# A change to a kernel

A Trainium2 kernel in raw Bass. Each change is traced through the code before it is run; then its result is given, and at the end why.

## The inputs

From the reference program:

~~~python
D_MODEL = 1024
BATCH = 1
SEQ = 256
DEPTH = 2
N_A = DEPTH // 2
N_B = DEPTH - N_A
Q_BLOCK = 128
RMS_EPS = 1e-6
FOX_HEADS = 16
FOX_HEAD_DIM = D_MODEL // FOX_HEADS
FOX_WIDTH = FOX_HEADS * FOX_HEAD_DIM
MLA_HEADS = 16
MLA_NOPE = 64
MLA_ROPE = 32
MLA_V = 64
KV_RANK = 4 * MLA_V
Q_RANK = 12 * MLA_V
ROPE_THETA = 10000.0
D_FF = ((8 * D_MODEL // 3 + 255) // 256) * 256
DEPTH_2 = 1
CHUNK = 64
N_MEM = 256
EPS = 1e-6
SB_HEADS = 8
SB_HEAD_DIM = 64
SB_WIDTH = SB_HEADS * SB_HEAD_DIM
SB_Q_BLOCK = 128
GDN_HEADS = 4
GDN_HEAD_DIM = 128
GDN_WIDTH = GDN_HEADS * GDN_HEAD_DIM
CONV_WIDTH = 4
X_HEADS = 4
X_HEAD_DIM = D_MODEL // X_HEADS
PEER_HEADS = 8
PEER_KEYS = 128
PEER_EXPERTS = PEER_KEYS * PEER_KEYS
PEER_TOPK = 16
PEER_QDIM = 256
PEER_TOKEN_BLOCK = 128
IN_SPLIT_SIZES = (SB_WIDTH, SB_WIDTH, SB_WIDTH, GDN_WIDTH, GDN_WIDTH, GDN_WIDTH, GDN_WIDTH,
                  GDN_HEADS, GDN_HEADS, D_MODEL, D_MODEL)
_drawn_inputs = setup_inputs
def setup_inputs(seed=0):
    out = dict(first_inputs(seed))
    for name, value in second_inputs(seed + 1).items():
        if name != "x":
            out[name + "_2"] = value
    return out
def setup_inputs(seed=0):
    import zlib
    import numpy as np
    out = dict(_drawn_inputs(seed))
    spreads = {}
    factors = {'kv_norm': 4.293,
     'ckv_norm': 3.917,
     'cq_norm': 5.163,
     'gdn_norm_g_2': 4.373,
     'g_cross_2': 6.994,
     'g_mem_2': 6.084,
     'g_final_2': 8.03,
     'g_peer_2': 8.0}
    for name, (base, spread) in spreads.items():
        noise = np.random.default_rng([zlib.crc32(name.encode()), seed]).standard_normal(out[name].shape)
        drawn = base * np.exp(spread * noise) if base else spread * noise
        out[name] = __import__('jax').numpy.asarray(drawn.astype(out[name].dtype))
    for name, factor in factors.items():
        out[name] = (out[name] * factor).astype(out[name].dtype)
    return out
~~~

## The kernel

This version passes the check below. Parts that the changes do not touch are left out, as marked.

~~~python
from contextlib import ExitStack, contextmanager
import numpy as np
import concourse.bass as bass
from concourse import mybir
F32, F32R, U32, I32 = mybir.dt.float32, mybir.dt.float32r, mybir.dt.uint32, mybir.dt.int32
ALU, ACT = mybir.AluOpType, mybir.ActivationFunctionType
AX = mybir.AxisListType.X
ds = bass.ds
P = 128
NT = 2
S = NT * P
D = 1024
KC = D // P
# ... lines 14 to 18 left out
PAIRS = 8
# ... lines 20 to 68 left out
class Tally:
# ... lines 70 to 72 left out
    def add(self, sem, n=1):
        if self.i is None:
            self.base[sem] = self.base.get(sem, 0) + n
        else:
            self.local[sem] = self.local.get(sem, 0) + n
# ... lines 78 to 81 left out
    def next(self, sem, n=1):
        self.add(sem, n)
        return self.due(sem)
    @contextmanager
    def loop(self, label, n):
        key = f"{self.name}:{label}"
        self.per = self.per_iter.get(key, {})
        with self.eng.Fori(0, n) as i:
            self.i = i
            yield i
        found = {s.name: k for s, k in self.local.items()}
        self.per_iter[key] = found
        for s, k in self.local.items():
            self.base[s] = self.base.get(s, 0) + n * k
        self.local, self.i, self.per = {}, None, {}
def program(nc, a, out, per_iter):
    with ExitStack() as ctx:
        def sb(name, shape, dt=F32):
            return ctx.enter_context(nc.sbuf_tensor(name, shape, dt))
        sems = {}
        def sem(name):
            if name not in sems:
                sems[name] = ctx.enter_context(nc.semaphore(name))
            return sems[name]
# ... lines 106 to 113 left out
        ps = ctx.enter_context(nc.psum_tensor("ps", [P, 8, 512], F32))
        CT = sb("CT", [P, NCONST])
        SLOT, SLOTR = zip(*(twin(f"SLOT{s}", [P, 4096]) for s in range(4)))
        H = sb("H", [P, NT, D])
        XS = sb("XS", [P, NT, D])
        XT, XTR = twin("XT", [P, KC, S])
        XT2, XT2R = twin("XT2", [P, KC, S])
        V = sb("V", [P, NT, D])
        OT, OTR = twin("OT", [P, KC, S])
        ROWG = sb("ROWG", [P, D])
        GCOL = sb("GCOL", [P, P])
        WF, WFR = twin("WF", [P, KC, 16])
        SS = sb("SS", [P, 16])
        RS = sb("RS", [P, 16])
        BF = sb("BF", [P, 16])
        SM = sb("SM", [P, 64])
        def const(name, rows=P):
            o, w = _COLS[name]
            return CT[0:rows, o:o + w]
        IDENT = const("ident")
        def arena(off, *shape, parts=P):
            n = int(np.prod(shape))
            v = AR[0:parts, off:off + n]
            assert off + n <= 18200, (off, n)
            if len(shape) == 1:
                return v
            names = "abcde"[:len(shape)]
            return v.rearrange(f"p ({' '.join(names)}) -> p {' '.join(names)}", **{m: k for m, k in zip(names, shape)})
        def halves(off, *shape):
            return view(ARH[:, off:off + int(np.prod(shape))], *shape)
        def view(x, *shape):
            names = "abcde"[:len(shape)]
            return x.rearrange(f"p ({' '.join(names)}) -> p {' '.join(names)}", **{m: k for m, k in zip(names, shape)})
        QT = arena(0, 2, S)
        KT = arena(512, 2, S)
        LG = arena(1024, 2, 512)
# ... lines 150 to 159 stand in the diff
        WPAD = arena(10592, KC, 96)
        KVA = arena(11360, NT, 768)
        CKT = arena(12896, 2, S)
# ... lines 163 to 166 left out
        WGU = halves(0, 2, 2, 2, KC, P)
# ... lines 168 to 218 left out
        POSI = sb("POSI", [P, S], I32)
        full = {r: [sem(f"full_{r}{b}") for b in range(8)] for r in "va"}
        free = {r: [sem(f"free_{r}{b}") for b in range(8)] for r in "va"}
# ... lines 222 to 227 stand in the diff
            shape = list(x.shape)
            names = "abc"[:len(shape) - 1]
            lhs = " ".join(names[:-1]) + f" ({names[-1]} o)"
            return x.rearrange(f"p {lhs} -> p {' '.join(names)} o", o=1).to_broadcast(shape + [n])
        def outer(x, n):
            return x.rearrange("p (o m) -> p o m", o=1).to_broadcast([x.shape[0], n, x.shape[1]])
        def hd(X, t, h):
            return X[:, t, h * P:(h + 1) * P]
# ... lines 236 to 243 left out
        def rows(w, c0, c1):
            return w[:, c0:c1].rearrange("(k p) n -> p k n", p=P)
        x_in, mem_in = a["x"][0].rearrange("(t p) d -> p t d", p=P), a["mem_2"][0].rearrange("(t p) d -> p t d", p=P)
        fw = a["fox_w_in"][0]
# ... lines 248 to 256 left out
        GAINS = [(n_, flat_rows(a[src])) for n_, src in (
# ... lines 258 to 261 left out
        def _(sp):
            T = Tally(sp, "sp", per_iter)
            def fill(s, *pairs, arrival=here):
                sp.wait_ge(used[s], T.due(used[s]))
                for dst, src in pairs:
                    sp.dma_start(dst, src).then_inc(arrival[s], 16)
                T.add(used[s])
            def slot(s, *shape):
                return view(SLOT[s][:, 0:int(np.prod(shape))], *shape)
            def row_gain(src):
                sp.wait_ge(sem("rowg_used"), T.due(sem("rowg_used")))
                sp.dma_start(ROWG[:], src.to_broadcast([P, D])).then_inc(sem("rowg_here"), 16)
                T.add(sem("rowg_used"))
            def qk(q_src, k_src):
                fill(0, (slot(0, q_src.shape[1], q_src.shape[2]), q_src))
                fill(1, (slot(1, k_src.shape[1], k_src.shape[2]), k_src))
            def dyn(w, off, n=P):
                return w[:, ds(off, n)].rearrange("(k p) n -> p k n", p=P)
# ... lines 280 to 290 left out
            sp.dma_start(IDENT, a["consts"][:, 0:P]).then_inc(sem("ident_here"), 16)
            sp.dma_start(H[:], x_in).then_inc(sem("x_here"), 16)
            for name, src in GAINS:
                r0 = g_at[name]
                sp.dma_start(SLOT[0][r0:r0 + src.shape[0], 0:P], src).then_inc(here[0], 16)
            T.add(used[0])
            sp.dma_start(WF[:], rows(fw, 3072, 3088)).then_inc(sem("wf_here"), 16)
            sp.dma_start(BF[:], a["fox_b_f"].to_broadcast([P, 16])).then_inc(sem("wf_here"), 16)
# ... lines 299 to 312 stand in the diff
            fill(1, (slot(1, 4, QR), w_dq[:, 0:4, :]))
            fill(2, (slot(2, 4, QR), w_dq[:, 4:8, :]))
            fill(3, (slot(3, 2, D), w_uv))
            qk(rows(w_uq, 0, 192), w_uk[:, :, 0:P])
            with T.loop("mla", PAIRS - 1) as i:
                qk(dyn(w_uq, i * 192 + 192, 192), w_uk[:, :, ds(i * P + P, P)])
# ... lines 319 to 328 left out
            sp.wait_ge(used[0], T.due(used[0]))
            fill(0, (slot(0, KC, 8), rows(w_in, 3584, 3592)))
            for k_, name in enumerate(("gdn_a_log_2", "gdn_dt_bias_2")):
                sp.dma_start(GSM[:, 4 * k_:4 * k_ + 4], a[name].to_broadcast([P, 4])).then_inc(sem("gsm_here"), 16)
            sp.dma_start(GDNG, a["gdn_norm_g_2"].rearrange("o d -> d o")).then_inc(sem("gsm_here"), 16)
# ... lines 334 to 339 left out
            sp.wait_ge(sem("merged_ready"), 1)
            sp.dma_start(MEM, mem_in).then_inc(sem("mem_here"), 16)
# ... lines 342 to 350 left out
            sp.wait_ge(used[1], T.due(used[1]))
# ... lines 352 to 356 left out
            for t in range(NT):
                sp.wait_ge(sem("result"), t + 1)
                sp.dma_start(y[:, t, :], H[:, t, :]).then_inc(sem("out_done"), 16)
            sp.wait_ge(sem("out_done"), 16 * NT)
        @block.tensor
        def _(pe):
            T = Tally(pe, "pe", per_iter)
            pending = []
            def first(ins):
                if pending:
                    ins.then_inc(pending.pop(0), 1)
            def take(*banks):
                for b in banks:
                    pe.wait_ge(free["v"][b], T.due(free["v"][b]))
                    pe.wait_ge(free["a"][b], T.due(free["a"][b]))
            evacuated = take
            def release(s):
                pending.append(used[s])
            def flush():
                for _ in range(len(pending)):
                    take(7)
                    first(pe.matmul(ps[:, 7, 0:1], const("zero"), CT[:, 0:1], start=True, stop=True))
            def group(outp, pairs):
                pairs = list(pairs)
                for n_, (l, r) in enumerate(pairs):
                    m = pe.matmul(outp, l, r, start=(n_ == 0), stop=(n_ == len(pairs) - 1))
                    if n_ < len(pairs) - 1:
                        first(m)
                return m
            def tr(outp, src):
                return pe.transpose(outp, src, IDENT)
            def slot(s, *shape):
                return view(SLOT[s][:, 0:int(np.prod(shape))], *shape)
# ... lines 390 to 411 left out
            def norm_t(reader="v"):
                turned(H, KC, reader=reader)
                evacuated(0, 1, 2, 3)
            def cols(X, t, k):
                return X[:, k, t * P:(t + 1) * P]
            def row_tile(s, banks, X, n=512, reader="v"):
                pe.wait_ge(here[s], T.next(here[s], 16))
                w = slot(s, KC, n)
                for t in range(NT):
                    take(banks[t])
# ... lines 422 to 427 stand in the diff
                    row_tile(2 + c, (2 * c, 2 * c + 1), X)
            def out_begin(ready):
                pe.wait_ge(here[2], T.next(here[2], 16))
                for t in range(NT):
                    take(6 + t)
                    for k in range(ready):
                        first(pe.matmul(ps[:, 6 + t, :], cols(OT, t, k), slot(2, KC, 512)[:, k, :], start=(k == 0), stop=False))
            def out_end(ready, bank):
                evacuated(bank)
                for t in range(NT):
                    for k in range(ready, KC):
                        m = pe.matmul(ps[:, 6 + t, :], cols(OT, t, k), slot(2, KC, 512)[:, k, :], start=False, stop=(k == KC - 1))
                    m.then_inc(full["v"][6 + t], 1)
                    T.add(free["v"][6 + t])
                release(2)
                row_tile(3, (2, 3), OT)
            def qk_part(s_):
                if s_ == 0:
                    take(0)
                pe.wait_ge(here[s_], T.next(here[s_], 16))
# ... lines 448 to 455 left out
            def flip(hh):
                pe.wait_ge(sem("probs_ready"), T.next(sem("probs_ready")))
                take(3 + hh)
                for n_ in range(3):
                    m = tr(ps[:, 3 + hh, n_ * P:(n_ + 1) * P], PR[:, hh, n_ * P:(n_ + 1) * P])
                    if n_ < 2:
                        first(m)
                m.then_inc(full["a"][3 + hh], 1)
                T.add(free["a"][3 + hh])
            def mix_values(i, hh):
                evacuated(3 + hh)
                if hh == 0:
                    take(5)
                v0, v1 = (V[:, kt, ds((i * 2 + hh) * 64, 64)] for kt in range(2))
                group(ps[:, 5, hh * 64:hh * 64 + 64], [(PT[:, hh, 0:P], v0)])
                m = group(ps[:, 5, P + hh * 64:P + hh * 64 + 64], [(PT[:, hh, P:2 * P], v0), (PT[:, hh, 2 * P:3 * P], v1)])
                if hh == 1:
                    m.then_inc(full["v"][5], 1)
                    T.add(free["v"][5])
            def turn():
                evacuated(5)
                take(2)
                for t in range(NT):
                    m = tr(ps[:, 2, t * P:(t + 1) * P], ON[:, t, :])
                m.then_inc(full["a"][2], 1)
                T.add(free["a"][2])
            def attend(i, turn_before=True):
                flip(0)
                flip(1)
                mix_values(i, 0)
                if turn_before:
                    turn()
                mix_values(i, 1)
            def thirds(l, r):
                return [(l(0), r(0)), (l(0), r(1)), (l(1), r(0))]
            def ffn(l):
# ... lines 492 to 494 left out
                pe.wait_ge(sem("xh_ready"), T.next(sem("xh_ready")))
# ... lines 496 to 523 left out
                pending.append(sem("dn_used1"))
# ... lines 525 to 527 left out
            T.add(free["a"][2])
            pe.wait_ge(here[0], T.next(here[0], 16 * len(GAINS)))
            take(0)
# ... lines 531 to 544 stand in the diff
            group(ps[:, 4, 0:16], [(const("upto"), LF[:, 0, :])])
            m = group(ps[:, 4, 16:32], [(const("upto"), LF[:, 1, :]), (const("ones"), LF[:, 0, :])])
            m.then_inc(full["v"][4], 1)
            T.add(free["v"][4])
            evacuated(4)
            take(5)
            for t in range(NT):
# ... lines 552 to 566 stand in the diff
                    take(1 + hh)
# ... lines 568 to 591 stand in the diff
            take(4)
            group(ps[0:96, 4, 0:S], ((WPAD[:, k, :], XT2[:, k, :]) for k in range(KC))).then_inc(full["a"][4], 1)
            T.add(free["a"][4])
            pe.wait_ge(here[0], T.next(here[0], 16))
            for t in range(NT):
                take(t)
                group(ps[:, t, 0:KVR], ((cols(XT2, t, k), slot(0, KC, 288)[:, k, 0:KVR]) for k in range(KC))).then_inc(full["a"][t], 1)
                T.add(free["a"][t])
            release(0)
            pe.wait_ge(here[1], T.next(here[1], 16))
            pe.wait_ge(here[2], T.next(here[2], 16))
# ... lines 603 to 617 left out
            pe.wait_ge(here[3], T.next(here[3], 16))
            for c in range(2):
                for t in range(NT):
                    b = (4, 5)[t]
                    take(b)
                    group(ps[:, b, :], ((cols(CKT, t, k), slot(3, 2, D)[:, k, 512 * c:512 * c + 512]) for k in range(2))).then_inc(full["v"][b], 1)
# ... lines 624 to 627 left out
            def mla_proj():
                pe.wait_ge(here[0], T.next(here[0], 16))
# ... lines 630 to 635 left out
                pe.wait_ge(here[1], T.next(here[1], 16))
# ... lines 637 to 682 left out
            def sb_sums():
                for hh in range(2):
# ... lines 685 to 690 left out
                    group(o_[:, S:3 * P], [(const("from_"), k_[:, S:3 * P])]).then_inc(full["v"][3 + hh], 1)
                    T.add(free["v"][3 + hh])
            def sb_mix(i):
                take(5)
                for hh in range(2):
                    pe.wait_ge(sem("probs_ready"), T.next(sem("probs_ready")))
# ... lines 697 to 904 left out
                pe.wait_ge(sem("probs_ready"), T.next(sem("probs_ready")))
# ... lines 906 to 999 left out
            pending.append(sem("co_used"))
            tile_turned(1, (1, 2))
            tile_query(1, (1, 2), 7)
            def query(q):
                if q == 0:
                    pe.wait_ge(here[0], T.next(here[0], 16))
                take(4 + q)
                group(ps[:, 4 + q, 0:S], ((PW[:, q, k, :], XT[:, k, :]) for k in range(KC))).then_inc(full["a"][4 + q], 1)
                T.add(free["a"][4 + q])
            def match():
                release(0)
                pe.wait_ge(here[1], T.next(here[1], 16))
# ... lines 1012 to 1044 left out
            for t in range(NT):
                for g in range(4):
                    mix_v(t, g)
                for b in (2 * t, 2 * t + 1):
                    pe.matmul(ps[:, b, 0:1], const("zero"), XT[:, 0, 0:1], start=False, stop=True).then_inc(full["v"][b], 1)
                    T.add(free["v"][b])
        @block.scalar
        def _(act):
# ... lines 1053 to 1055 left out
            def signal(name):
                spare.append(len(spare) % 64)
                act.copy(ASCR[:, spare[-1]:spare[-1] + 1], CT[:, 0:1]).then_inc(sem(name) if isinstance(name, str) else name, 1)
# ... lines 1059 to 1065 left out
            def probs(blocks):
                act.wait_ge(sem("max_ready"), T.next(sem("max_ready")))
                for n_, (dst, src) in blocks:
                    m = act.activation(dst, src, ACT.Exp, bias=SM[:, n_:n_ + 1], accum_out=SM[:, 8 + n_:9 + n_])
                m.then_inc(sem("probs_ready"), 1)
            def two_probs():
                for hh in range(2):
                    probs([(4 * hh + t, (PR[:, hh, c], LG[:, hh, c])) for t, c in enumerate((slice(0, P), slice(P, 3 * P)))])
            def turned_probs():
                for hh in range(2):
                    act.wait_ge(full["a"][3 + hh], T.next(full["a"][3 + hh]))
                    act.copy(PT[:, hh, 0:384], ps[:, 3 + hh, 0:384]).then_inc(free["a"][3 + hh], 1)
            def ot_copy(i, b=2):
                act.wait_ge(full["a"][b], T.next(full["a"][b]))
                act.copy(OT[:, ds(i, 1), :].rearrange("p o s -> p (o s)"), ps[:, b, 0:S]).then_inc(free["a"][b], 1)
            def qk_copy(scale):
                act.wait_ge(full["a"][0], T.next(full["a"][0]))
                act.mul(QT[:, 0, :], ps[:, 0, 0:S], scale)
                act.copy(KT[:, 0, :], ps[:, 0, S:2 * S]).then_inc(free["a"][0], 1)
            def high_gu(b):
                act.wait_ge(raw_here[b], T.next(raw_here[b], 32))
                act.copy(WGU[:, b, 0].rearrange("p g k n -> p (g k n)"), SLOT[b][:, 0:2 * KC * P]).then_inc(sem("high_ready"), 1)
            def high_dn(b):
                act.wait_ge(raw_here[2 + b], T.next(raw_here[2 + b], 16))
                act.wait_ge(sem(f"dn_used{b}"), T.due(sem(f"dn_used{b}")))
                act.copy(WDN[:, b, 0, :], SLOT[2 + b][:, 0:D]).then_inc(sem("high_ready"), 1)
# ... lines 1092 to 1095 left out
            def high_norm(dst, name):
                for g in range(4):
                    act.wait_ge(full["a"][g], T.next(full["a"][g]))
                    for k in (2 * g, 2 * g + 1):
                        m = act.activation(dst[:, k, :], ps[:, g, k % 2 * S:k % 2 * S + S], ACT.Copy, scale=gcol(name, k, 1))
                    m.then_inc(sem("norm_high"), 1)
# ... lines 1102 to 1114 left out
                for b in range(2):
                    gated(b)
            root()
# ... lines 1118 to 1123 stand in the diff
                act.wait_ge(full["a"][0], T.next(full["a"][0]))
                act.copy(QT[64:80, 0, :], IDENT[64:80, ds(h + 64, 1)].to_broadcast([16, S]))
                act.copy(QT[0:16, 1, :], IDENT[0:16, ds(h + 1, 1)].to_broadcast([16, S]))
                act.mul(QT[0:64, 0, :], ps[0:64, 0, 0:S], 0.125)
                act.mul(QT[64:P, 1, :], ps[64:P, 0, 0:S], 0.125).then_inc(free["a"][0], 1)
# ... lines 1129 to 1148 stand in the diff
            act.dma_start(WPAD[:, :, 64:96], rows(a["w_kv_a"], 256, 288)).then_inc(sem("wpad_here"), 16)
            act.wait_ge(sem("angle_ready"), T.next(sem("angle_ready")))
            act.activation(COS[0:96, 0, :], ANG[0:96, 0, :], ACT.Sin)
            act.activation(SIN[0:96, 0, :], ANG[0:96, 1, :], ACT.Sin).then_inc(sem("sin_ready"), 1)
            act.wait_ge(full["a"][4], T.next(full["a"][4]))
            act.copy(KRT[0:96, :], ps[0:96, 4, 0:S]).then_inc(free["a"][4], 1)
            for t in range(NT):
                act.wait_ge(full["a"][t], T.next(full["a"][t]))
                act.copy(KVA[:, t, 0:KVR], ps[:, t, 0:KVR]).then_inc(free["a"][t], 1)
# ... lines 1158 to 1160 left out
            for t in range(NT):
                for c in range(2):
                    b = (2, 3, 6, 7)[2 * t + c]
                    act.wait_ge(full["a"][b], T.next(full["a"][b]))
                    act.copy(KVA[:, t, 384 * c:384 * c + 384], ps[:, b, 0:384]).then_inc(free["a"][b], 1)
            signal("kva_ready")
            root()
            def mla_copy():
                act.wait_ge(full["a"][0], T.next(full["a"][0]))
                act.copy(QRAW[0:96, :, :], view(ps[0:96, 0, :], 2, S)).then_inc(free["a"][0], 1)
                act.wait_ge(full["a"][6], T.next(full["a"][6]))
                act.copy(KT[0:64, :, :], view(ps[0:64, 6, :], 2, S)).then_inc(free["a"][6], 1)
# ... lines 1173 to 1195 left out
            def sb_probs():
                for hh in range(2):
                    act.wait_ge(sem("expo_ready"), T.next(sem("expo_ready")))
                    act.activation(PR[:, hh, 0:384], LG[:, hh, 0:384], ACT.Exp).then_inc(sem("probs_ready"), 1)
# ... lines 1200 to 1217 left out
            for n_, b in enumerate((0, 7, 2, 3, 4, 5)):
                act.wait_ge(full["a"][b], T.next(full["a"][b]))
                act.copy(PRE[:, 2 * n_:2 * n_ + 2, CONV - 1:], view(ps[:, b, :], 2, S)).then_inc(free["a"][b], 1)
# ... lines 1221 to 1242 left out
            for t in range(NT):
                act.wait_ge(full["a"][4 + t], T.next(full["a"][4 + t]))
                act.copy(AT[:, t, :], ps[:, 4 + t, :]).then_inc(free["a"][4 + t], 1)
            signal("at_ready")
            gate_out(3, 1)
            for t in range(NT):
                act.wait_ge(full["a"][6 + t], T.next(full["a"][6 + t]))
                act.copy(QKT[:, t, :], ps[:, 6 + t, :]).then_inc(free["a"][6 + t], 1)
            for lev in range(1, 6):
                for t in range(NT):
                    act.wait_ge(full["a"][t], T.next(full["a"][t]))
                    act.copy(PP[:, t, :], ps[:, t, :]).then_inc(free["a"][t], 1)
# ... lines 1255 to 1257 left out
            for t in range(NT):
                act.wait_ge(full["a"][2 + t], T.next(full["a"][2 + t]))
                act.copy(WT[:, t, :], ps[:, 2 + t, :]).then_inc(free["a"][2 + t], 1)
# ... lines 1261 to 1265 left out
            def cross_copy():
# ... lines 1267 to 1269 left out
                act.copy(KT[:], view(ps[:, 6, :], 2, S)).then_inc(free["a"][6], 1)
            def cross_turned():
                act.wait_ge(full["a"][3], T.next(full["a"][3]))
                act.copy(PT[:, 0, :], ps[:, 3, :]).then_inc(free["a"][3], 1)
            def cross_out(i):
                act.wait_ge(full["a"][5], T.next(full["a"][5]))
                act.copy(OT[:, ds(i * 2, 2), :], view(ps[:, 5, :], 2, S)).then_inc(free["a"][5], 1)
# ... lines 1277 to 1294 left out
            def query_copy(q):
                act.wait_ge(full["a"][4 + q], T.next(full["a"][4 + q]))
                act.copy(QP[:, q, :], ps[:, 4 + q, 0:S]).then_inc(free["a"][4 + q], 1)
# ... lines 1298 to 1303 left out
            def diagonals(t, g):
                act.wait_ge(sem("av_ready"), T.next(sem("av_ready")))
                for j in range(4 * g, 4 * g + 4):
                    act.activation(DIAG[:, j, :], IDENT, ACT.Copy, scale=AV[:, t, j:j + 1]).then_inc(sem("diag_ready"), 1)
# ... lines 1308 to 1313 left out
            for t in range(NT):
                root_of(t)
                for q in range(2):
                    act.wait_ge(full["a"][4 + q], T.next(full["a"][4 + q]))
                    act.copy(QP[:, q, t * P:(t + 1) * P], ps[:, 4 + q, 0:P]).then_inc(free["a"][4 + q], 1)
# ... lines 1319 to 1326 left out
            weigh(1, between=lambda: root_of(0))
            root_of(1)
        @block.gpsimd
        def _(pool):
            T = Tally(pool, "pool", per_iter)
            pool.memset(QT[64:P, 0, :], 0.0)
# ... lines 1333 to 1338 stand in the diff
                for j in range(RING):
                    if j == LATE and first:
                        pool.wait_ge(sem("co_used"), 1)
                    pool.wait_ge(ring_used[j], T.next(ring_used[j]))
                    pool.indirect_dma_start(PAIR[j], None, pairs, bass.IndirectOffsetOnAxis(IX[:, t, j:j + 1], 0)).then_inc(gathered[j], 16)
# ... lines 1344 to 1347 left out
        def _(dve):
            T = Tally(dve, "dve", per_iter)
            chain = sem("dve_chain")
            TT, TS, STT = dve.tensor_tensor, dve.tensor_scalar, dve.scalar_tensor_tensor
            def settled(*banks):
                for b in banks:
                    dve.wait_ge(free["v"][b], T.due(free["v"][b]))
# ... lines 1355 to 1381 left out
            def gained(X, name, n_chunks, banks=(0, 1, 2, 3), X2=None, name2=None):
                for g in range(n_chunks // 2):
                    b = banks[g % len(banks)]
                    dve.wait_ge(full["v"][b], T.next(full["v"][b]))
                    src = view(ps[:, b, :], 2, S)
                    if X2 is not None:
                        TT(X2[:, 2 * g:2 * g + 2, :], src, inner(gcol(name2, 2 * g, 2), S), ALU.mult)
                    TT(X[:, 2 * g:2 * g + 2, :], src, inner(gcol(name, 2 * g, 2), S), ALU.mult).then_inc(free["v"][b], 1)
                    T.add(free["v"][b])
            def norm(name, X=None, X2=None, name2=None, src=None, squared=True):
                scaled(H if src is None else src, D, squared).then_inc(sem("xs_ready"), 1)
# ... lines 1393 to 1400 left out
            def residual(banks_of=lambda c, t: 2 * c + t, order=None):
                for c in range(2):
                    for t in range(NT):
# ... lines 1404 to 1408 left out
                        settled(b)
# ... lines 1410 to 1412 left out
            def neg_max(hh):
                link_before = [(0, slice(0, P)), (1, slice(P, 3 * P))]
                for t, c in link_before:
# ... lines 1416 to 1426 stand in the diff
                        m = TS(ON[:, t, hh * 64:hh * 64 + 64], ps[:, 5, t * P + hh * 64:t * P + hh * 64 + 64],
                               SM[:, 16 + 4 * hh + t:17 + 4 * hh + t], None, ALU.mult)
                m.then_inc(free["v"][5], 1)
                T.add(free["v"][5])
            def low(out_, x, high):
                return TT(out_, x, high.bitcast(F32), ALU.subtract)
# ... lines 1433 to 1436 left out
            def low_dn(b):
                dve.wait_ge(sem("high_ready"), T.next(sem("high_ready")))
                low(WDN[:, b, 1, :], SLOT[2 + b][:, 0:D], WDN[:, b, 0, :]).then_inc(used[2 + b], 1)
                signal(f"dn_split{b}")
            def gated(b):
# ... lines 1442 to 1446 left out
                low(HT[:, b, 1, :], SG[:, b, :], HT[:, b, 0, :]).then_inc(free["v"][4 + b], 1)
                T.add(free["v"][4 + b])
            def low_norm(dst, high, name):
                for g in range(4):
                    dve.wait_ge(sem("norm_high"), T.next(sem("norm_high")))
                    for k in (2 * g, 2 * g + 1):
                        m = STT(dst[:, k, :], ps[:, g, k % 2 * S:k % 2 * S + S], gcol(name, k, 1), high[:, k, :].bitcast(F32), ALU.mult, ALU.subtract)
                    m.then_inc(free["v"][g], 1)
                    T.add(free["v"][g])
                    settled(g)
                spare.append(34 + len(spare) % 24)
                return dve.tensor_copy(SM[:, spare[-1]:spare[-1] + 1], SM[:, 33:34])
# ... lines 1459 to 1462 left out
            def ffn(l):
                scaled(H, D, squared=True).then_inc(sem("xs_ready"), 1)
                low_norm(XH[:, 1], XH[:, 0], f"ffn{l}").then_inc(sem("xh_ready"), 1)
# ... lines 1466 to 1483 left out
            dve.wait_ge(sem("ident_here"), T.next(sem("ident_here"), 16))
            scaled(H, D).then_inc(sem("xs_ready"), 1)
            dve.wait_ge(full["v"][0], T.next(full["v"][0]))
# ... lines 1487 to 1498 stand in the diff
            dve.wait_ge(chain, T.next(chain))
            signal("logf_ready")
            dve.wait_ge(full["v"][4], T.next(full["v"][4]))
            dve.tensor_copy(CQ[:], view(ps[:, 4, 0:32], NT, 16)).then_inc(free["v"][4], 1)
            T.add(free["v"][4])
            dve.wait_ge(full["v"][5], T.next(full["v"][5]))
            TS(CUMT[:], ps[0:16, 5, 0:S], -1.0, None, ALU.mult).then_inc(free["v"][5], 1)
# ... lines 1506 to 1511 stand in the diff
                    dve.wait_ge(full["v"][1 + hh], T.next(full["v"][1 + hh]))
                    STT(LG[:, hh, 0:P], ps[:, 1 + hh, 0:P], CQ[:, 0, ds(i * 2 + hh, 1)], CAUSAL[:, P:2 * P], ALU.add, ALU.add)
                    STT(LG[:, hh, P:3 * P], ps[:, 1 + hh, P:3 * P], CQ[:, 1, ds(i * 2 + hh, 1)], CAUSAL, ALU.add, ALU.add).then_inc(free["v"][1 + hh], 1)
# ... lines 1515 to 1527 stand in the diff
            signal("wpad_here")
            norm("attn1", X2=XT2, name2="kv")
            dve.wait_ge(sem("pos_here"), T.next(sem("pos_here"), 16))
            R96 = slice(0, 96)
# ... lines 1532 to 1537 left out
            for n_, quarter in ((0, 0.25), (1, 0.0)):
                x, k = ANG[R96, n_, :], posf
                TS(k, ang, 1.0 / TWO_PI, quarter, ALU.mult, ALU.add).then_inc(chain, 1)
# ... lines 1541 to 1543 left out
                TS(k, k, MAGIC, None, ALU.subtract).then_inc(chain, 1)
# ... lines 1545 to 1551 left out
                TS(x, x, quarter * TWO_PI, 3.1415925, ALU.add, ALU.min).then_inc(chain, 1)
# ... lines 1553 to 1629 left out
            def sb_tail():
# ... lines 1631 to 1637 left out
                dve.tensor_copy(ON[:], view(ps[:, 5, 0:S], 2, P)).then_inc(free["v"][5], 1)
# ... lines 1639 to 1646 left out
            T.add(sem("probs_ready"), 8)
# ... lines 1648 to 1823 left out
                dve.tensor_reduce(SM[:, 0:2], view(LG[:, 0, :], 2, S), AX, ALU.max, negate=True).then_inc(sem("max_ready"), 1)
            def cross_tail():
                dve.wait_ge(sem("probs_ready"), T.next(sem("probs_ready")))
# ... lines 1827 to 1879 left out
            def route(t, ready=False):
# ... lines 1881 to 1909 left out
                TT(view(CAND[:, t, :], 16, 16), inner(TV[:, t, 0, :], 16), outer(TV[:, t, 1, :], 16), ALU.add).then_inc(chain, 1)
# ... lines 1911 to 1958 left out
            def finish(t):
# ... lines 1960 to 1972 left out
                TS(RS[:, t:t + 1], SS[:, 2:3], 1.0 / D, EPS, ALU.mult, ALU.add).then_inc(chain, 1)
# ... lines 1974 to 1987 left out
            with T.loop("peer", PH - 1) as i:
                for t in range(NT):
                    unit(t)
                    route(t)
            unit(0)
# ... lines 1993 to 2007 stand in the diff
    "pe:ffn1": dict(gu_split0=1, free_v4=1, gu_split1=1, free_v5=1, dn_split0=1, dn_split1=1),
    "pe:sb": dict(free_v1=1, free_v2=1, slot_here0=16, slot_here1=16, free_a0=1, keep_ready=2, free_v3=1, free_v4=1, free_a6=1,
        probs_ready=2, free_v5=1),
# ... lines 2011 to 2024 stand in the diff
    "dve:ffn1": dict(silu_ready=2, dve_chain=4, free_v4=1, high_ready=4, free_v5=1),
    "dve:sb": dict(full_v1=1, free_v1=1, full_v2=1, free_v2=1, ln_ready=2, dve_chain=2, full_v3=1, free_v3=1, full_v4=1,
        free_v4=1, full_v5=1, free_v5=1),
    "dve:cross": dict(full_v1=1, free_v1=1, probs_ready=1, dve_chain=1, full_v4=1, free_v4=1),
    "dve:peer": dict(gathered0=32, gathered1=32, gathered2=32, gathered3=32, gate_exp=2, dve_chain=32, gathered4=32, gathered5=32,
# ... lines 2030 to 2055 left out
~~~

## The check

Each version is built for the chip and then run in the instruction-level simulator with its race detector on. The run must end, and the outputs must be finite and agree with the reference within bounds. A version can fail by a data race, a semaphore race, a deadlock, NaN or inf, wrong values, a read of memory that it has not written, or a refusal by the build. The simulator fills memory that was never written with NaN and refuses most reads of bytes that still belong to an earlier tile.

## Change 1, to the kernel above

~~~diff
--- before.py
+++ after.py
@@ -150,10 +150,14 @@
         PR = arena(2048, 2, 512)
         PT = arena(3072, 2, 512)
         ON = arena(4096, 2, 128)
-        LF = arena(8704, NT, 16)
-        LF2 = arena(8736, NT, 16)
-        CQ = arena(8768, NT, 16)
-        CUMT = arena(8800, S, parts=16)
+        XHL = (XTR, XT2R)
+        WFH, WFL = halves(8704, KC, 16), WFR[:]
+        HIGH = [halves(4608, 2, KC, P), halves(6656, 2, KC, P), halves(9216, KC, 512), halves(13312, KC, 512)]
+        OTHL = (OTR, view(SLOTR[0][:, 2048:4096], KC, S))
+        LF = arena(8832, NT, 16)
+        LF2 = arena(8864, NT, 16)
+        CQ = arena(8896, NT, 16)
+        CUMT = arena(8928, S, parts=16)
         QRAW = arena(9056, 2, S)
         COS = arena(9568, 2, S)
         SIN = arena(10080, 2, S)
@@ -222,6 +226,8 @@
         here = [sem(f"slot_here{s}") for s in range(4)]
         used = [sem(f"slot_used{s}") for s in range(4)]
         raw_here = [sem(f"raw_here{s}") for s in range(4)]
+        split = [sem("pair_split"), sem("pair_split"), sem("split2"), sem("split3")]
+        weight_high = sem("weight_high")
         ring_used = [sem(f"ring_used{j}") for j in range(RING)]
         gathered = [sem(f"gathered{j}") for j in range(RING)]
         def inner(x, n):
@@ -299,14 +305,18 @@
             fill(2, (slot(2, KC, 512), rows(fw, 2048, 2560)))
             sp.dma_start(CT[:, P:], a["consts"][:, P:]).then_inc(sem("const_here"), 16)
             fill(3, (slot(3, KC, 512), rows(fw, 2560, 3072)))
+            def pair(i):
+                w = slot(i % 2, 2, KC, P)
+                fill(i % 2, (w[:, 0], rows(fw, i * P, i * P + P)), (w[:, 1], rows(fw, D + i * P, D + i * P + P)))
+            pair(0)
+            pair(1)
             sp.wait_ge(sem("cumt_ready"), 1)
             sp.wait_ge(sem("pads_ready"), 1)
             sp.dma_start(KT[64:80, 0, :], CUMT).then_inc(sem("negcum_here"), 16)
             sp.dma_start(KT[0:16, 1, :], CUMT).then_inc(sem("negcum_here"), 16)
-            qk(rows(fw, 0, P), rows(fw, D, D + P))
-            with T.loop("fox", PAIRS - 1) as i:
-                qk(dyn(fw, i * P + P), dyn(fw, i * P + (D + P)))
             two_tiles(a["fox_w_o"][0])
+            for i in range(2, PAIRS):
+                pair(i)
             ffn(0)
             fill(0, (slot(0, KC, 288), rows(a["w_kv_a"], 0, 288)))
             sp.dma_start(POSI[0:96, :], a["positions"].to_broadcast([96, S])).then_inc(sem("pos_here"), 16)
@@ -422,6 +432,23 @@
                     group(ps[:, banks[t], 0:n], ((cols(X, t, k), w[:, k, :]) for k in range(KC))).then_inc(full[reader][banks[t]], 1)
                     T.add(free[reader][banks[t]])
                 release(s)
+            def parted(s, n=1, loads=1):
+                T.add(here[s], 16 * loads)
+                pe.wait_ge(split[s], T.next(split[s], n))
+            def low_of(s, *shape):
+                return view(SLOTR[s][:, 0:int(np.prod(shape))], *shape)
+            def tile_thirds(X, t, s, ks):
+                w = (HIGH[s], low_of(s, KC, 512))
+                return sum((thirds(lambda h: cols(X[h], t, k), lambda h: w[h][:, k, :]) for k in ks), [])
+            def row_thirds(s, banks, X, n, between=None):
+                parted(s, n)
+                for t in range(NT):
+                    take(banks[t])
+                    group(ps[:, banks[t], :], tile_thirds(X, t, s, range(KC))).then_inc(full["v"][banks[t]], 1)
+                    T.add(free["v"][banks[t]])
+                    if t == 0 and between:
+                        between()
+                release(s)
             def out_proj(X, bank):
                 evacuated(bank)
                 for c in range(2):
@@ -531,14 +558,20 @@
             tr(ps[:, 0, 0:P], SLOT[0][:, 0:P]).then_inc(full["v"][0], 1)
             T.add(free["v"][0])
             release(0)
-            norm_t()
+            norm_t("a")
             pe.wait_ge(sem("wf_here"), T.next(sem("wf_here"), 32))
             take(4)
-            for t in range(NT):
-                m = group(ps[:, 4, 16 * t:16 * t + 16], ((cols(XT, t, k), WF[:, k, :]) for k in range(KC)))
-            m.then_inc(full["v"][4], 1)
+            pe.wait_ge(sem("xh_ready"), T.next(sem("xh_ready")))
+            group(ps[0:16, 4, 0:S], sum((thirds(lambda h: (WFH, WFL)[h][:, k, :], lambda h: XHL[h][:, k, :]) for k in range(KC)), [])).then_inc(full["v"][4], 1)
             T.add(free["v"][4])
-            row_tile(2, (0, 1), XT)
+            def logits_back():
+                evacuated(4)
+                take(5)
+                for t in range(NT):
+                    m = pe.transpose(ps[:, 5, 16 * t:16 * t + 16], CUMT[:, t * P:(t + 1) * P], IDENT[0:16, 0:16])
+                m.then_inc(full["v"][5], 1)
+                T.add(free["v"][5])
+            row_thirds(2, (0, 1), XHL, 4, between=logits_back)
             pe.wait_ge(sem("logf_ready"), T.next(sem("logf_ready")))
             pe.wait_ge(sem("const_here"), T.next(sem("const_here"), 16))
             take(4)
@@ -552,15 +585,31 @@
                 m = tr(ps[0:16, 5, t * P:(t + 1) * P], CQ[:, t, :])
             m.then_inc(full["v"][5], 1)
             T.add(free["v"][5])
-            row_tile(3, (2, 3), XT)
+            row_thirds(3, (2, 3), XHL, 4)
             evacuated(2, 3)
-            def fox_proj():
+            def fox_proj(i):
+                p = i % 2
+                parted(p, loads=2)
+                w = (HIGH[p], low_of(p, 2, KC, P))
                 for s_, b in ((0, 0), (1, 6)):
                     take(b)
-                    pe.wait_ge(here[s_], T.next(here[s_], 16))
-                    group(ps[:, b, 0:S], ((slot(s_, KC, P)[:, k, :], XT[:, k, :]) for k in range(KC))).then_inc(full["a"][b], 1)
+                    group(ps[:, b, 0:S], sum((thirds(lambda h: w[h][:, s_, k, :], lambda h: XHL[h][:, k, :]) for k in range(KC)), [])).then_inc(full["a"][b], 1)
                     T.add(free["a"][b])
-                    release(s_)
+                release(p)
+            def fox_turn():
+                evacuated(5)
+                take(7)
+                for t in range(NT):
+                    m = tr(ps[:, 7, t * P:(t + 1) * P], ON[:, t, :])
+                m.then_inc(full["a"][7], 1)
+                T.add(free["v"][7])
+            def fox_attend(i):
+                flip(0)
+                flip(1)
+                mix_values(i, 0)
+                if i:
+                    fox_turn()
+                mix_values(i, 1)
             def fox_scores():
                 evacuated(0, 6)
                 for hh in range(2):
@@ -568,24 +617,29 @@
                     first(pe.matmul(ps[:, 1 + hh, 0:P], QT[:, hh, 0:P], KT[:, hh, 0:P], start=True, stop=True))
                     pe.matmul(ps[:, 1 + hh, P:3 * P], QT[:, hh, P:S], KT[:, hh, :], start=True, stop=True).then_inc(full["v"][1 + hh], 1)
                     T.add(free["v"][1 + hh])
-            fox_proj()
+            fox_proj(0)
             pe.wait_ge(sem("negcum_here"), T.next(sem("negcum_here"), 32))
-            flush()
-            assert not pending
+            for i in range(PAIRS - 1):
+                fox_scores()
+                fox_proj(i + 1)
+                fox_attend(i)
             fox_scores()
-            fox_proj()
-            attend(0, turn_before=False)
-            assert not pending
-            with T.loop("fox", PAIRS - 2) as i:
-                fox_scores()
-                fox_proj()
-                attend(i + 1)
-                assert not pending
-            fox_scores()
-            out_begin(PAIRS - 2)
-            attend(PAIRS - 1)
-            turn()
-            out_end(PAIRS - 2, 2)
+            parted(2, 4)
+            for t, b in ((0, 6), (1, 0)):
+                take(b)
+                for n_, (l_, r_) in enumerate(tile_thirds(OTHL, t, 2, range(PAIRS - 2))):
+                    first(pe.matmul(ps[:, b, :], l_, r_, start=(n_ == 0), stop=False))
+            fox_attend(PAIRS - 1)
+            fox_turn()
+            evacuated(7)
+            for t, b in ((0, 6), (1, 0)):
+                pairs = tile_thirds(OTHL, t, 2, range(PAIRS - 2, KC))
+                for n_, (l_, r_) in enumerate(pairs):
+                    m = pe.matmul(ps[:, b, :], l_, r_, start=False, stop=(n_ == len(pairs) - 1))
+                m.then_inc(full["v"][b], 1)
+                T.add(free["v"][b])
+            release(2)
+            row_thirds(3, (2, 3), OTHL, 4)
             ffn(0)
             norm_t()
             pe.wait_ge(sem("wpad_here"), T.next(sem("wpad_here"), 17))
@@ -1118,6 +1172,9 @@
             act.wait_ge(sem("ident_here"), T.next(sem("ident_here"), 16))
             for credit in (free["a"][3], free["a"][5], free["a"][2], *ring_used):
                 signal(credit)
+            act.wait_ge(sem("wf_here"), 32)
+            act.copy(WFH, WF[:]).then_inc(sem("norm_high"), 1)
+            high_norm(XHL[0], "attn0")
             act.wait_ge(sem("absz_ready"), T.next(sem("absz_ready")))
             softplus_part(LF2[:]).then_inc(sem("ln_ready"), 1)
             def fox_copy(h):
@@ -1129,20 +1186,19 @@
                 act.wait_ge(full["a"][6], T.next(full["a"][6]))
                 act.copy(KT[0:64, 0, :], ps[0:64, 6, 0:S])
                 act.copy(KT[64:P, 1, :], ps[64:P, 6, 0:S]).then_inc(free["a"][6], 1)
+            def fox_turned(i):
+                act.wait_ge(full["a"][7], T.next(full["a"][7]))
+                act.copy(OTHL[0][:, i, :], ps[:, 7, 0:S]).then_inc(sem("ot_high"), 1)
             act.wait_ge(sem("pads_ready"), 1)
             fox_copy(0)
-            two_probs()
-            fox_copy(2)
-            turned_probs()
-            with T.loop("fox", PAIRS - 2) as i:
+            for i in range(PAIRS):
                 two_probs()
-                fox_copy(i * 2 + 4)
+                if i < PAIRS - 1:
+                    fox_copy(2 * i + 2)
                 turned_probs()
-                ot_copy(i)
-            two_probs()
-            turned_probs()
-            ot_copy(PAIRS - 2)
-            ot_copy(PAIRS - 1)
+                if i:
+                    fox_turned(i - 1)
+            fox_turned(PAIRS - 1)
             ffn(0)
             root()
             act.wait_ge(sem("wpad_here"), 1)
@@ -1333,6 +1389,27 @@
             pool.memset(QT[0:64, 1, :], 0.0)
             pool.memset(KT[64:P, 0, :], 0.0)
             pool.memset(KT[0:64, 1, :], 0.0).then_inc(sem("pads_ready"), 1)
+            def quarter(s, g, low=False):
+                if g == 0:
+                    pool.wait_ge(here[s], T.next(here[s], 16))
+                ks = slice(2 * g, 2 * g + 2)
+                raw = view(SLOT[s][:], KC, 512)[:, ks, :]
+                if not low:
+                    pool.tensor_copy(HIGH[s][:, ks, :], raw).then_inc(weight_high, 1)
+                    return
+                pool.tensor_copy(HIGH[s][:, ks, :], raw).then_inc(sem("pool_high"), 1)
+                pool.wait_ge(sem("pool_high"), T.next(sem("pool_high")))
+                pool.tensor_tensor(view(SLOTR[s][:], KC, 512)[:, ks, :], raw, HIGH[s][:, ks, :].bitcast(F32), ALU.subtract).then_inc(split[s], 1)
+            T.add(here[0], 16 * len(GAINS))
+            pool.wait_ge(sem("pads_ready"), 1)
+            for s in (2, 3):
+                for g in range(4):
+                    quarter(s, g)
+            for n_ in range(PAIRS):
+                p = n_ % 2
+                pool.wait_ge(here[p], T.next(here[p], 32))
+                pool.tensor_copy(HIGH[p], view(SLOT[p][:, 0:2 * KC * P], 2, KC, P)).then_inc(weight_high, 1)
+                quarter(2 + n_ // 4, n_ % 4, low=True)
             pairs = a["peer_uv"]
             def gather(t, first=False):
                 pool.wait_ge(sem("expert_ready"), T.next(sem("expert_ready")))
@@ -1416,11 +1493,13 @@
                     m = dve.tensor_reduce(SM[:, 4 * hh + t:4 * hh + t + 1], LG[:, hh, c], AX, ALU.max, negate=True)
                 m.then_inc(sem("max_ready"), 1)
             CAUSAL = const("causal")
-            def attend_tail(i):
+            def attend_tail(i, between=None):
                 for hh in range(2):
                     dve.wait_ge(sem("probs_ready"), T.next(sem("probs_ready")))
                 dve.reciprocal(SM[:, 16:24], SM[:, 8:16]).then_inc(chain, 1)
                 dve.wait_ge(chain, T.next(chain))
+                if between:
+                    between()
                 dve.wait_ge(full["v"][5], T.next(full["v"][5]))
                 for hh in range(2):
                     for t in range(NT):
@@ -1487,12 +1566,29 @@
             dve.tensor_copy(GCOL[:], ps[:, 0, 0:P]).then_inc(free["v"][0], 1)
             T.add(free["v"][0])
             settled(0)
-            gained(XT, "attn0", KC)
+            def low_quarters(s):
+                for g in range(4):
+                    ks = slice(2 * g, 2 * g + 2)
+                    dve.wait_ge(weight_high, T.next(weight_high))
+                    low(view(SLOTR[s][:], KC, 512)[:, ks, :], view(SLOT[s][:], KC, 512)[:, ks, :], HIGH[s][:, ks, :]).then_inc(split[s], 1)
+            def low_pair(i):
+                p = i % 2
+                dve.wait_ge(weight_high, T.next(weight_high))
+                low(view(SLOTR[p][:, 0:2 * KC * P], 2, KC, P), view(SLOT[p][:, 0:2 * KC * P], 2, KC, P), HIGH[p]).then_inc(split[p], 1)
             dve.wait_ge(sem("wf_here"), T.next(sem("wf_here"), 32))
+            dve.wait_ge(sem("norm_high"), T.next(sem("norm_high")))
+            low(WFL, WF[:], WFH).then_inc(chain, 1)
+            dve.wait_ge(chain, T.next(chain))
+            low_norm(XHL[1], XHL[0], "attn0").then_inc(sem("xh_ready"), 1)
+            low_quarters(2)
             dve.wait_ge(full["v"][4], T.next(full["v"][4]))
-            TT(LF[:], view(ps[:, 4, 0:32], NT, 16), outer(BF[:], NT), ALU.add).then_inc(free["v"][4], 1)
+            dve.tensor_copy(CUMT[:], ps[0:16, 4, 0:S]).then_inc(free["v"][4], 1)
             T.add(free["v"][4])
-            settled(4)
+            low_quarters(3)
+            dve.wait_ge(full["v"][5], T.next(full["v"][5]))
+            TT(LF[:], view(ps[:, 5, 0:32], NT, 16), outer(BF[:], NT), ALU.add).then_inc(free["v"][5], 1)
+            T.add(free["v"][5])
+            settled(5)
             absolute(LF2[:], LF[:]).then_inc(sem("absz_ready"), 1)
             dve.wait_ge(sem("ln_ready"), T.next(sem("ln_ready")))
             STT(LF[:], LF[:], 0.0, LF2[:], ALU.min, ALU.subtract).then_inc(chain, 1)
@@ -1506,6 +1602,8 @@
             T.add(free["v"][5])
             settled(5)
             signal("cumt_ready")
+            low_pair(0)
+            low_pair(1)
             values(lambda c, t: 2 * c + t)
             def fox_scores(i):
                 for hh in range(2):
@@ -1515,13 +1613,18 @@
                     T.add(free["v"][1 + hh])
                     settled(1 + hh)
                     neg_max(hh)
-            with T.loop("fox", PAIRS - 1) as i:
+            def turned_low(i):
+                dve.wait_ge(sem("ot_high"), T.next(sem("ot_high")))
+                TT(OTHL[1][:, i, :], ps[:, 7, 0:S], OTHL[0][:, i, :].bitcast(F32), ALU.subtract).then_inc(free["v"][7], 1)
+                T.add(free["v"][7])
+            for i in range(PAIRS):
                 fox_scores(i)
-                attend_tail(i)
-            fox_scores(PAIRS - 1)
-            attend_tail(PAIRS - 1)
+                attend_tail(i, between=(lambda: low_pair(i + 2)) if i + 2 < PAIRS else None)
+                if i:
+                    turned_low(i - 1)
+            turned_low(PAIRS - 1)
             first_gu()
-            residual(lambda c, t: (6, 2)[c] + t)
+            residual(lambda c, t: ((6, 0), (2, 3))[c][t])
             ffn(0)
             dve.memset(WPAD[:], 0.0).then_inc(chain, 1)
             dve.wait_ge(chain, T.next(chain))
@@ -1993,15 +2096,12 @@
             unit(1, between=lambda: finish(0))
             finish(1)
 PER_ITER = {
-    "sp:fox": dict(slot_used0=1, slot_used1=1),
     "sp:ffn0": dict(slot_used0=1, slot_used1=1, slot_used2=1, slot_used3=1),
     "sp:mla": dict(slot_used0=1, slot_used1=1),
     "sp:ffn1": dict(slot_used0=1, slot_used1=1, slot_used2=1, slot_used3=1),
     "sp:sb": dict(slot_used0=1, slot_used1=1),
     "sp:cross": dict(slot_used0=1, slot_used1=1),
     "sp:route": dict(slot_used0=1, slot_used1=1),
-    "pe:fox": dict(free_v1=1, free_v2=1, slot_here0=16, free_a0=1, slot_here1=16, free_a6=1, probs_ready=2, free_a3=1, free_a4=1,
-        free_a2=1, free_v5=1),
     "pe:ffn0": dict(gu_split0=1, free_v4=1, gu_split1=1, free_v5=1, dn_split0=1, dn_split1=1),
     "pe:mla": dict(free_v1=1, free_v2=1, slot_here0=16, free_a0=1, slot_here1=16, free_a6=1, free_v7=1, probs_ready=2, free_a3=1,
         free_a4=1, free_a2=1, free_v5=1),
@@ -2011,14 +2111,12 @@
     "pe:cross": dict(free_v1=1, slot_here0=16, free_a0=1, slot_here1=16, free_a6=1, probs_ready=1, free_a3=1, free_a5=1,
         free_v4=1),
     "pe:peer": dict(slot_here0=16, free_a4=1, diag_ready=32, free_a5=1, slot_here1=16, free_v7=1),
-    "act:fox": dict(max_ready=2, full_a0=1, full_a6=1, full_a3=1, full_a4=1, full_a2=1),
     "act:ffn0": dict(full_a4=1, raw_here0=32, full_a5=1, raw_here1=32, raw_here2=16, dn_used0=1, raw_here3=16, dn_used1=1),
     "act:mla": dict(max_ready=2, full_a0=1, full_a6=1, full_a3=1, full_a4=1, full_a2=1),
     "act:ffn1": dict(full_a4=1, raw_here0=32, full_a5=1, raw_here1=32, raw_here2=16, dn_used0=1, raw_here3=16, dn_used1=1),
     "act:sb": dict(absz_ready=2, act_chain=2, full_a0=1, expo_ready=2, full_a6=1),
     "act:cross": dict(max_ready=1, full_a0=1, full_a6=1, full_a3=1, full_a5=1),
     "act:peer": dict(full_a4=1, dots_ready=8, av_ready=8, full_a5=1, best_ready=2),
-    "dve:fox": dict(full_v1=1, free_v1=1, full_v2=1, free_v2=1, probs_ready=2, dve_chain=1, full_v5=1, free_v5=1),
     "dve:ffn0": dict(silu_ready=2, dve_chain=4, free_v4=1, high_ready=4, free_v5=1),
     "dve:mla": dict(full_v1=1, free_v1=1, full_v2=1, free_v2=1, full_v7=1, dve_chain=2, free_v7=1, probs_ready=2, full_v5=1,
         free_v5=1),
~~~

### Trace

1. Hunks in order:
- Arena: `WFH` 8704..8832, `HIGH[0]` 4608..6656, `HIGH[1]` 6656..8704, `HIGH[2]` 9216..13312, `HIGH[3]` 13312..17408. `LF`, `LF2`, `CQ`, `CUMT` move to 8832..9184. `OTHL[1]` is the upper half of `SLOTR[0]`.
- Semaphores: `split` (slots 0 and 1 share `pair_split`) and `weight_high`.
- SP: `pair(i)` puts two DMAs in one slot; `two_tiles` moves before pairs 2..7.
- PE helpers: `parted`, `tile_thirds`, `row_thirds`.
- PE start: `norm_t("a")`, transposed gate logits, `logits_back` in bank 5.
- PE fox: unrolled; `fox_turn` uses bank 7 instead of bank 2; output partials use banks 6 and 0.
- ACT: `WFH` copy, `high_norm`, `fox_turned`.
- Pool: `quarter` and pair rounding.
- DVE: `low_quarters`, `low_pair`, `turned_low`, new residual banks.
- Tables: fox entries removed.

2. Arena. `CUMT` ends at 9184, below `HIGH[2]` at 9216. `HIGH[3]` ends at 17408, below 18200. `CUMT` crosses `QRAW` at 9056, but `QRAW` belongs to the later MLA stage. `OTHL[1]` occupies columns 2048..4095 of slot 0; pairs use columns 0..2047, and `high_gu` also reads only `0:2 * KC * P`, 2048 columns. These overlays close.

3. WF split. ACT waits `wf_here` 32 and copies `WF` to `WFH`, making `norm_high` 1. DVE waits 1 and overwrites `WF` in place through `WFL`, then waits on `chain`. `low_norm` waits `norm_high` 2..5, and each group ends in `settled(g)`, so `xh_ready` follows the low writes. The body of `turned` is left out; `high_norm` and `low_norm` already pair with `full["a"]` and `free["v"]` in the FFN. Does ACT read `GCOL` too early? The DVE copy of `GCOL` frees bank 0, and DVE's own `settled(0)` follows; the take for bank 0 inside `turned` is in the left-out lines, so nothing is claimed from it.

4. Gate logits. PE writes `ps[0:16,4,0:S]`; DVE copies it into `CUMT` and raises `free_v4`. `logits_back` does `evacuated(4)`, takes 5, and transposes two [16,128] slices to [128,16]. DVE waits `full_v5` before building `LF`. The later rewrite of `CUMT` waits for the next `full_v5`, after those transposes. Ordered.

5. Is there a cycle among Pool, SP, DVE and PE? Pool gives `weight_high` 1..8 for slots 2 and 3, then 9 for pair 0, then waits for `w_o` in slot 2. SP needs `used[2]`, which pops at the first matmul of the two-pair cumulative group, and `cumt_ready`. Neither needs `low_pair(1)`. Pool then rounds pair 1 (10), DVE splits it and runs `values`, PE passes `evacuated(2, 3)`, and `fox_proj(0)` pops `used[3]`, letting `w_o` tile 3 load. Pair 2 loads once `fox_scores(0)` pops `used[0]`. Middle trip n_=4: Pool waits `here[0]` for pair 4 and `here[3]` for tile 3, and neither load needs that trip. Last trip, pair 7: Pool raises `weight_high` 16, and DVE takes it in `attend_tail(5)`; PE needs it in `fox_proj(7)` at trip 6. No cycle.

6. `split[2]` reaches 4 from DVE. Pool adds 4 more only after the reload that follows `used[2]`, so after PE's first wait. PE then waits 8. `pair_split` is raised by DVE alone, in order. In `quarter(..., low=True)` Pool waits `pool_high` between the copy and the subtraction, the kind of wait the Trainium skill's GPSIMD page asks for between dependent Pool instructions on different cores. No semaphore ambiguity.

7. Bank 7 in turn. PE: `evacuated(5)`, `take(7)`, two transposes, `full["a"][7]`, `T.add(free["v"][7])`. ACT `fox_turned` copies to `OTHL[0][:, i, :]` and raises `ot_high`. DVE `turned_low` waits for it, writes `OTHL[1][:, i, :]`, and raises `free["v"][7]`. The ACT and DVE reads of the bank are sequenced. A PE reader of chunk i therefore needs the `free_v7` of that turn, unless another wait covers it.

8. Which turns precede the partial output product? `fox_attend(i)` calls `fox_turn` for i=1..6, turning pairs 0..5. At i=1 chunk 0 is turned; at i=4 chunk 3; at i=6 chunk 5. Each turn's `take(7)` proves the preceding one evacuated, so the turn at i=6 proves chunks 0..4. Chunk 5 has no such successor before the product.

9. Is chunk 5 covered by another wait? After `fox_attend(6)`, PE runs:
- `fox_scores()`: `evacuated(0, 6)` covers ACT's `fox_copy(14)`; `take(1)` and `take(2)` cover the DVE scores of pair 6.
- `parted(2, 4)`: Pool's quarters, done at n_=3.
- `take(6)`, `take(0)`: again `fox_copy(14)`.

ACT's trip 6 is `two_probs`, `fox_copy(14)`, `turned_probs`, `fox_turned(5)`. The last increment PE has consumed is from `turned_probs`, before the chunk 5 copy. DVE's trip 6 is `fox_scores(6)`, `attend_tail(6)`, `turned_low(5)`; of these PE has consumed only the `free_v1` and `free_v2` of those scores.

10. The product then does `tile_thirds(OTHL, t, 2, range(PAIRS - 2))`, k=0..5, and for k=5 reads `OTHL[0][:, 5, :]` and `OTHL[1][:, 5, :]`. The first wait past those writes is `probs_ready` in `flip(0)` of `fox_attend(PAIRS - 1)`, or the later `evacuated(7)`, both after these matmuls. In the old code `turn` used bank 2 and `fox_scores` took bank 2 for hh=1, so `free["a"][2]` from `ot_copy(5)` ordered this read. The move to bank 7 dropped that edge.

11. The remaining chunks 6 and 7 follow `fox_turn()` and `evacuated(7)`, which covers both. The residual reads banks 6, 0, 2, 3, matching PE. `HIGH[0]` and `HIGH[1]` are free when FFN staging overwrites them, since that staging follows the pair 7 turn.

12. Weighing: the counts let every queue advance, and no space or operand refusal was found. The unordered access to chunk 5 of `OTHL` by PE against ACT and DVE holds on every schedule as a missing edge. The forecast is that the detector reports it; stale bytes could also give wrong numbers, but the race comes first.

Verdict before the run: it fails with a data race (chance of passing: 5 in 100).

### Result

The version failed with a data race.

~~~text
RaceCondition: Single-core race (core 0)
READ(OT_R_56) without proper synchronization with prior op WRITE(OT_R_56) which is Activation instruction #127, but this READ is only synchronized with Activation instructions through #126.
Prior Instruction I-5034 : ACT TensorCopy wait:S[full_a7]>=6 out=[dt.float32r@OT_R_56_set+1280:[[2048, 128], [1, 256]]] in=[dt.float32@ps_set+3584:[[4096, 128], [1, 256]]]  update:S[ot_high]++1
Current Instruction I-1321 :  PE Matmult out=[dt.float32@ps_set+3072:[[4096, 128], [1, 512]]] in=[dt.float32r@ARH_49_set+11776:[[17408, 128], [1, 512]], dt.float32r@OT_R_56_set+1280:[[2048, 128], [1, 128]]] start_tensor_calc=False stop_tensor_calc=False tile_size=(128, 128) tile_position=(0, 0) 
~~~

## Trying a fix

Steps 9 and 10 found it: `OT_R_56_set+1280` is chunk 5, written by ACT #127 after `full_a7>=6` and read by the bank 6 matmul. PE lacks the sixth `free_v7`; `evacuated(7)` before the partial product supplies it and covers `OTHL[1]` too, keeping bank 7.

~~~diff
--- before.py
+++ after.py
@@ -625,4 +625,5 @@
                 fox_attend(i)
             fox_scores()
+            evacuated(7)
             parted(2, 4)
             for t, b in ((0, 6), (1, 0)):
~~~

The sixth `free_v7` comes from `turned_low(5)`, which first waits for ACT's `ot_high`, so both halves of chunk 5 are ordered before PE reads them. No cycle arises: `attend_tail(6)` and `fox_turned(5)` need only matmuls and transposes already issued in `fox_attend(6)`. No count or space changes. The remaining risk is a later fault hidden by this race, likely in left-out FFN staging, or a wrong value; the printed orders make a pass more probable. Chance of passing: 83 in 100.

The patched version passed the check.

The run confirms that `evacuated(7)` cures the fault and hides no second one in the simulator; the patched version was not run on a chip. It gives up an overlap: the products of chunks 0..4 now also wait for `turned_low(5)`. Moving chunk 5 to the second product would keep it (not run). The forecast's "need only matmuls and transposes already issued" is too narrow: `attend_tail(6)` also waits for ACT's `probs_ready`. PE's two `flip` calls in `fox_attend(6)` have already waited for those increments, so there is still no cycle.

## Why change 1 failed

The deciding rule comes from the message, and the Trainium skill's architecture page agrees: engines run independently and meet only through semaphores. Before the change, the `take(1 + hh)` of `fox_scores` for hh=1 also waited for `ot_copy`'s credit on bank 2, which protected the early product. A chip is therefore exposed to stale operands too; no run shows it (not run).

The trace in hindsight. The forecast was right. Steps 8 to 10 decided it, and they hold. The message confirms ACT's half. The DVE half, `OTHL[1]`, is not in the message, but the code leaves it equally unordered, and the same repair covers it.

Step 3 left the body of `turned` open, and step 11's FFN staging claim rests partly on left-out lines such as `first_gu`. The patched version, which differs from the failing one by one line, settles for the simulator the doubts about arena overlays, the Pool, SP, DVE and PE cycle, and the `split` counts.

To carry over. When a change moves an intermediate to another PSUM bank, list which later waits on the old bank also ordered reads of the copied result, and check the last chunk before each early consumer, since it has no following turn to prove it evacuated.
